# A change to a kernel

A Trainium2 kernel in raw Bass for eight cores. Each change is traced through the code before it is run; then its result is given, and at the end why.

## The reference

~~~python
import jax, jax.numpy as jnp
from jax import lax
import numpy as np
D_MODEL = 2048
BATCH = 8
SEQ = 2048
DEPTH = 1
CHUNK = 64
SUB_CHUNK = 16
N_SUB = CHUNK // SUB_CHUNK
A_HEADS = 8
A_HEAD_DIM = 128
A_WIDTH = A_HEADS * A_HEAD_DIM
B_HEADS = 4
B_KEY_DIM = 128
B_VAL_DIM = 256
B_KEY_WIDTH = B_HEADS * B_KEY_DIM
B_VAL_WIDTH = B_HEADS * B_VAL_DIM
GK_RANK = 16
GATE_LOGIT_NORMALIZER = 16.0
IN_WIDTH = 4 * A_WIDTH + 2 * B_KEY_WIDTH + 2 * B_VAL_WIDTH + GK_RANK + 2 * D_MODEL
FFN_HIDDEN = -(-(8 * D_MODEL) // (3 * 256)) * 256
N_MOD = 6
EPS = 1e-6
kernel_name = "hgrn2_gla_parallel_hybrid_adaln"
def _in_split_points():
    sizes = [A_WIDTH] * 4 + [B_KEY_WIDTH] * 2 + [B_VAL_WIDTH] * 2 + [GK_RANK, D_MODEL, D_MODEL]
    return [int(v) for v in np.cumsum(sizes)[:-1]]
def rmsnorm(x, w):
    x32 = x.astype(jnp.float32)
    y = x32 * lax.rsqrt(jnp.mean(x32 * x32, axis=-1, keepdims=True) + EPS)
    return (y * w.astype(jnp.float32)).astype(x.dtype)
def to_heads(t, n_heads):
    b, s, hd = t.shape
    return t.reshape(b, s, n_heads, hd // n_heads).transpose(0, 2, 1, 3)
def gated_head_rmsnorm(o, gate, w):
    b, h, t, dv = o.shape
    y = o * lax.rsqrt(jnp.mean(o * o, axis=-1, keepdims=True) + EPS) * w.astype(jnp.float32)
    y = y.transpose(0, 2, 1, 3).reshape(b, t, h * dv)
    return (y * jax.nn.silu(gate.astype(jnp.float32))).astype(gate.dtype)
def chunked_gated_linear_recurrence(q, k, v, g):
    out_dtype = v.dtype
    q, k, v, g = (t.astype(jnp.float32) for t in (q, k, v, g))
    bsz, nh, seq, dk = q.shape
    dv = v.shape[-1]
    nc = seq // CHUNK
    def to_chunks(t):
        return t.reshape(bsz, nh, nc, CHUNK, t.shape[-1]).transpose(2, 0, 1, 3, 4)
    sub_idx = jnp.arange(CHUNK) // SUB_CHUNK
    mask_off = sub_idx[None, :] < jnp.arange(N_SUB)[:, None]
    mask_diag = jnp.tril(jnp.ones((SUB_CHUNK, SUB_CHUNK), dtype=bool))
    eye_sub = jnp.eye(N_SUB, dtype=jnp.float32)
    def step(state, inp):
        qc, kc, vc, gc = inp
        b = jnp.cumsum(gc, axis=2)
        o_inter = jnp.einsum('bhid,bhde->bhie', qc * jnp.exp(b), state)
        bs = b.reshape(bsz, nh, N_SUB, SUB_CHUNK, dk)
        qs = qc.reshape(bsz, nh, N_SUB, SUB_CHUNK, dk)
        ks = kc.reshape(bsz, nh, N_SUB, SUB_CHUNK, dk)
        ref = jnp.concatenate([jnp.zeros_like(bs[:, :, :1, -1]), bs[:, :, :-1, -1]], axis=2)
        q_off = qs * jnp.exp(bs - ref[:, :, :, None, :])
        expo_off = jnp.where(mask_off[None, None, :, :, None],
                             ref[:, :, :, None, :] - b[:, :, None, :, :], -jnp.inf)
        k_off = kc[:, :, None] * jnp.exp(expo_off)
        a_off = jnp.einsum('bhsid,bhsjd->bhsij', q_off, k_off)
        expo_d = jnp.where(mask_diag[None, None, None, :, :, None],
                           bs[:, :, :, :, None, :] - bs[:, :, :, None, :, :], -jnp.inf)
        a_diag = jnp.sum(qs[:, :, :, :, None, :] * ks[:, :, :, None, :, :] * jnp.exp(expo_d), axis=-1)
        a_diag = jnp.einsum('bhsij,sr->bhsirj', a_diag, eye_sub).reshape(bsz, nh, N_SUB, SUB_CHUNK, CHUNK)
        attn = a_off + a_diag
        o_intra = jnp.einsum('bhsij,bhje->bhsie', attn, vc).reshape(bsz, nh, CHUNK, dv)
        b_last = b[:, :, -1]
        k_dec = kc * jnp.exp(b_last[:, :, None, :] - b)
        new_state = jnp.exp(b_last)[..., None] * state + jnp.einsum('bhjd,bhje->bhde', k_dec, vc)
        return new_state, o_inter + o_intra
    state0 = jnp.zeros((bsz, nh, dk, dv), jnp.float32)
    _, o = lax.scan(step, state0, (to_chunks(q), to_chunks(k), to_chunks(v), to_chunks(g)))
    o = o.transpose(1, 2, 0, 3, 4).reshape(bsz, nh, seq, dv)
    return o.astype(out_dtype) if out_dtype != jnp.float32 else o
def hybrid_mixer(h, lower_bound, w_in, w_gk2, b_gk2, a_norm_w, b_norm_w, w_up_a, w_up_b, w_o):
    proj = h @ w_in
    (qa, fa, ia, ga, qb, kb, vb, gb, gk_low, ma, mb) = jnp.split(proj, _in_split_points(), axis=-1)
    f = lower_bound + (1.0 - lower_bound) * jax.nn.sigmoid(fa.astype(jnp.float32))
    o_a = chunked_gated_linear_recurrence(
        to_heads(jax.nn.silu(qa), A_HEADS), to_heads(1.0 - f, A_HEADS),
        to_heads(ia, A_HEADS), to_heads(jnp.log(f), A_HEADS))
    y_a = gated_head_rmsnorm(o_a.astype(jnp.float32), ga, a_norm_w)
    gk = jax.nn.log_sigmoid((gk_low @ w_gk2 + b_gk2).astype(jnp.float32)) / GATE_LOGIT_NORMALIZER
    o_b = chunked_gated_linear_recurrence(
        to_heads(qb, B_HEADS) * (B_KEY_DIM ** -0.5), to_heads(kb, B_HEADS),
        to_heads(vb, B_HEADS), to_heads(gk, B_HEADS))
    y_b = gated_head_rmsnorm(o_b.astype(jnp.float32), gb, b_norm_w)
    merged = jax.nn.sigmoid(ma) * (y_a @ w_up_a) + jax.nn.sigmoid(mb) * (y_b @ w_up_b)
    return merged @ w_o
def swiglu(h, w_ffn_in, w_ffn_out):
    gate, up = jnp.split(h @ w_ffn_in, 2, axis=-1)
    return (jax.nn.silu(gate) * up) @ w_ffn_out
def setup_inputs(seed: int = 0) -> dict:
    key = jax.random.key(seed)
    ks = jax.random.split(key, 20)
    D, L = D_MODEL, DEPTH
    def nrm(k, shape, s):
        return jax.random.normal(k, shape, jnp.float32) * s
    return {
        "x": nrm(ks[0], (BATCH, SEQ, D), 1.0),
        "c": nrm(ks[1], (BATCH, D), 1.0),
        "w_ada": nrm(ks[2], (L, D, N_MOD * D), 0.5 * D ** -0.5),
        "b_ada": nrm(ks[3], (L, N_MOD * D), 0.01),
        "norm1_w": 1.0 + nrm(ks[4], (L, D), 0.02),
        "w_in": nrm(ks[5], (L, D, IN_WIDTH), D ** -0.5),
        "w_gk2": nrm(ks[6], (L, GK_RANK, B_KEY_WIDTH), GK_RANK ** -0.5),
        "b_gk2": nrm(ks[7], (L, B_KEY_WIDTH), 0.01),
        "lb_param": nrm(ks[8], (L + 1, A_WIDTH), 0.5),
        "a_norm_w": 1.0 + nrm(ks[9], (L, A_HEAD_DIM), 0.02),
        "b_norm_w": 1.0 + nrm(ks[10], (L, B_VAL_DIM), 0.02),
        "w_up_a": nrm(ks[11], (L, A_WIDTH, D), A_WIDTH ** -0.5),
        "w_up_b": nrm(ks[12], (L, B_VAL_WIDTH, D), B_VAL_WIDTH ** -0.5),
        "w_o": nrm(ks[13], (L, D, D), D ** -0.5),
        "norm2_w": 1.0 + nrm(ks[14], (L, D), 0.02),
        "w_ffn_in": nrm(ks[15], (L, D, 2 * FFN_HIDDEN), D ** -0.5),
        "w_ffn_out": nrm(ks[16], (L, FFN_HIDDEN, D), FFN_HIDDEN ** -0.5),
        "final_norm_w": 1.0 + nrm(ks[17], (D,), 0.02),
    }
def reference(x, c, w_ada, b_ada, norm1_w, w_in, w_gk2, b_gk2, lb_param, a_norm_w, b_norm_w,
              w_up_a, w_up_b, w_o, norm2_w, w_ffn_in, w_ffn_out, final_norm_w):
    lb_all = jnp.cumsum(jax.nn.softmax(lb_param.astype(jnp.float32), axis=0), axis=0)
    cond = jax.nn.silu(c)
    for l in range(DEPTH):
        mod = (cond @ w_ada[l] + b_ada[l])[:, None, :]
        sh1, sc1, gt1, sh2, sc2, gt2 = jnp.split(mod, N_MOD, axis=-1)
        h = rmsnorm(x, norm1_w[l]) * (1.0 + sc1) + sh1
        x = x + gt1 * hybrid_mixer(h, lb_all[l], w_in[l], w_gk2[l], b_gk2[l], a_norm_w[l], b_norm_w[l],
                                   w_up_a[l], w_up_b[l], w_o[l])
        h = rmsnorm(x, norm2_w[l]) * (1.0 + sc2) + sh2
        x = x + gt2 * swiglu(h, w_ffn_in[l], w_ffn_out[l])
    return rmsnorm(x, final_norm_w)
~~~

## The kernel

This version passes the check below. Parts that the changes do not touch are left out, as marked.

~~~python
import numpy as np
import concourse.bass as bass
import concourse.mybir as mybir
from concourse.bass_utils import run_bass_kernel_spmd
from contextlib import ExitStack
F32 = mybir.dt.float32
BF16 = mybir.dt.bfloat16
AF = mybir.ActivationFunctionType
ALU = mybir.AluOpType
D = 2048
T = 2048
ST = 1024
NST = T // ST
EPS = 1e-6
UNIT = 512
KB = 1024
NSLOT = 6
GK = 4
SM_BADA = 0
SM_N1 = 96
SM_N2 = 112
SM_NF = 128
SM_LB0 = 144
SM_LB1 = 152
SM_ANW = 160
SM_BNW = 161
SM_BGK = 163
SM_C = 167
SM_LO = 183
NSM = 184
KA = 10
TABLE = {AF.Tanh: 'S', AF.Silu: 'S', AF.Ln: 'L', AF.Exp: 'L'}
class Tl:
    def __init__(self, base, name, off, ncols, dtype, parts=128, p0=0, keys=None, gran=0):
        self.base, self.name, self.off, self.ncols, self.dtype = base, name, off, ncols, dtype
        self.parts, self.p0, self.fixed, self.gran = parts, p0, keys, gran
# ... lines 37 to 50 left out
        self.keys = keys or tuple((name, unit, u) for u in range(off // unit, (off + size - 1) // unit + 1))
    def cols(self, lo, hi, p0=None, parts=None):
        return Tl(self.base, self.name, self.off + lo * self.esz, hi - lo, self.dtype,
                  self.parts if parts is None else parts, self.p0 if p0 is None else p0, self.fixed, self.gran)
class Key:
    def __init__(self, ap, keys):
        self.ap, self.keys = ap, keys
# ... lines 58 to 60 left out
LAT = {'pe': 0.21, 'act': 0.12, 'dve': 0.10, 'pool': 0.15}
class Graph:
    def __init__(self, nc, es):
        self.nc, self.es = nc, es
        self.eng = {'pe': nc.tensor, 'act': nc.scalar, 'dve': nc.vector, 'pool': nc.gpsimd, 'sp': nc.sync}
        self.ops = []
        self.lastw = {}
        self.readers = {}
        self.K = 0.0
        self.nsem = 0
    def newsem(self, name):
        self.nsem += 1
        return self.es.enter_context(self.nc.semaphore(f"{name}_{self.nsem}"))
    def op(self, eng, fns, reads=(), writes=(), cost=0.2, key=0.0, dsem=None, nbytes=0, table=None, after=(), behind=()):
        o = Op()
        o.idx = len(self.ops)
        o.eng, o.cost, o.dsem, o.nbytes, o.table = eng, cost, dsem, nbytes, table
        o.fns = fns if isinstance(fns, (list, tuple)) else [fns]
        o.key = self.K + key + 1e-6 * o.idx
        preds = {}
        for t in reads:
            for k in t.keys:
                w = self.lastw.get(k)
                if w is not None:
                    preds[w] = 2
        for t in writes:
            for k in t.keys:
                w = self.lastw.get(k)
                if w is not None:
                    preds.setdefault(w, 1)
                for r in self.readers.get(k, ()):
                    preds.setdefault(r, 1)
        for a in after:
            preds.setdefault(a.idx, 1)
        for a in behind:
            preds.setdefault(a.idx, 0)
        preds.pop(o.idx, None)
        for t in reads:
            for k in t.keys:
                self.readers.setdefault(k, []).append(o.idx)
        for t in writes:
            for k in t.keys:
                self.lastw[k] = o.idx
                self.readers[k] = []
        o.preds = preds
        self.ops.append(o)
        return o
# ... lines 108 to 215 left out
def build_nc(trace=None):
    nc = bass.Bass("TRN2", target_bir_lowering=False)
    def din(name, shape):
        return nc.dram_tensor(name, list(shape), F32, kind="ExternalInput").ap()
    xT = din("xT", [16, 128, T])
# ... lines 221 to 232 left out
    w_fi_d = din("w_fi_l", [88, 128, 2048])
    w_fo_d = din("w_fo_l", [16, 128, 5632])
    outT = nc.dram_tensor("outT", [16, 128, T], F32, kind="ExternalOutput").ap()
    with ExitStack() as es:
        g = Graph(nc, es)
        SBb = es.enter_context(nc.sbuf_tensor("SB", [128, 207 * KB // 4], F32))
        PSb = [es.enter_context(nc.psum_tensor(f"PS{i}", [128, 512], F32)) for i in range(8)]
        def sb(off, n, dt, parts=128):
            return Tl(SBb, 'SB', off, n, dt, parts)
        def bank(i, dt=F32):
            return Tl(PSb[i], 'PS', 0, 512 if dt == F32 else 1024, dt, keys=(('PS', i),))
        o = 0
        def const(n, dt, gran=0):
            nonlocal o
            t = Tl(SBb, 'SB', o, n, dt, gran=gran)
            if gran:
                t = Tl(SBb, 'SB', o, n, dt, keys=None, gran=gran)
            o += (n * t.esz + 63) // 64 * 64
            return t
# ... lines 252 to 264 left out
        mod = const(96, F32, gran=4)
        a1 = const(16, F32, gran=4)
        a2 = const(16, F32, gran=4)
# ... lines 268 to 276 left out
        WOF = 16 * KB
        HT = 44 * KB
        MG = 76 * KB
        Y = 108 * KB
        Z = 140 * KB
        def ring(off, n, cols, dt):
            esz = 2 if dt == BF16 else 4
            tiles = [sb(off + i * cols * esz, cols, dt) for i in range(n)]
            st = [0]
            def nxt():
                st[0] += 1
                return tiles[(st[0] - 1) % n]
            return nxt
        hT = [sb(HT + 2 * KB * k, 1024, BF16) for k in range(16)]
        mg = [sb(MG + 2 * KB * k, 1024, BF16) for k in range(16)]
# ... lines 292 to 318 left out
        def dbank():
            dpos[0] += 1
            return dring[(dpos[0] - 1) % len(dring)]
        def sbank():
            spos[0] += 1
            return 4 + (spos[0] - 1) % 4
        wsem = [g.newsem("w") for _ in range(NSLOT)]
        wpos = [0]
        def isap(x):
            return isinstance(x, Tl)
        def act(out, in_, func, bias=None, scale=None, key=0.0):
            kw = {}
            if bias is not None:
                kw['bias'] = bias.ap if isap(bias) else bias
            if scale is not None:
                kw['scale'] = scale.ap if isap(scale) else scale
            aps = [x for x in (bias, scale) if isap(x)]
            n = in_.ncols
            cost = 0.19 + n * 0.000833 + 0.09 * len(aps)
            return g.op('act', lambda e: e.activation(out=out.ap, in_=in_.ap, func=func, **kw), reads=[in_] + aps,
                 writes=[out], cost=cost, key=key, table=TABLE.get(func))
        def tt(out, in0, in1, op, key=0.0, in1ap=None, outap=None, in0ap=None):
            return g.op('dve', lambda e: e.tensor_tensor(out=outap if outap is not None else out.ap,
                                                  in0=in0ap if in0ap is not None else in0.ap,
                                                  in1=in1ap if in1ap is not None else in1.ap, op=op),
                 reads=[in0, in1], writes=[out], cost=0.155 + in0.ncols * 0.00104, key=key)
        def padd(out, in0, in1, key=0.0):
            g.op('pool', lambda e: e.tensor_tensor(out=out.ap, in0=in0.ap, in1=in1.ap, op=ALU.add),
                 reads=[in0, in1], writes=[out], cost=0.3 + in0.ncols * 0.0027, key=key)
        def ts(out, in0, s1, s2, op0, op1, key=0.0):
            aps = [x for x in (s1, s2) if isap(x)]
            v1 = s1.ap if isap(s1) else s1
            v2 = s2.ap if isap(s2) else s2
            g.op('dve', lambda e: e.tensor_scalar(out=out.ap, in0=in0.ap, scalar1=v1, scalar2=v2, op0=op0, op1=op1),
                 reads=[in0] + aps, writes=[out], cost=0.16 + in0.ncols * 0.00052 + 0.05 * len(aps), key=key)
        def stt(out, in0, s, in1, op0, op1, key=0.0, accum=None):
            aps = [s] if isap(s) else []
            v = s.ap if isap(s) else s
            kw = {'accum_out': accum.ap} if accum is not None else {}
            return g.op('dve', lambda e: e.scalar_tensor_tensor(out=out.ap, in0=in0.ap, scalar=v, in1=in1.ap, op0=op0, op1=op1, **kw),
                 reads=[in0, in1] + aps, writes=[out] + ([accum] if accum is not None else []),
                 cost=0.2 + in0.ncols * 0.00104 + (0.1 if accum is not None else 0), key=key)
        def copy(out, in_, key=0.0, eng='dve', outap=None, inap=None, n=None):
            n = in_.ncols if n is None else n
            if eng == 'dve':
                f = 0.00052 if in_.name == 'SB' else 0.00104
                g.op('dve', lambda e: e.tensor_copy(out=outap if outap is not None else out.ap,
                                                    in_=inap if inap is not None else in_.ap),
                     reads=[in_], writes=[out], cost=0.155 + n * f, key=key)
            else:
                act(out, in_, AF.Copy, key=key)
        def dma(q, out, in_, sem, reads=(), writes=(), nbytes=0, key=0.0, after=(), behind=()):
            oa = out.ap if hasattr(out, 'keys') else out
            ia = in_.ap if hasattr(in_, 'keys') else in_
            return g.op(q, lambda e: e.dma_start(out=oa, in_=ia), reads=list(reads), writes=list(writes), dsem=sem,
                        nbytes=nbytes, cost=0.6, key=key, after=after, behind=behind)
        def memset(t, v):
            g.op('dve', lambda e: e.memset(t.ap, v), writes=[t], cost=0.1 + t.ncols * 0.001)
        def mm(fns, reads, writes, cost, key=0.0):
            g.op('pe', fns, reads=reads, writes=writes, cost=cost, key=key)
        hold = []
        def wload(src, ncols, key=0.0, after=()):
            i = wpos[0] % NSLOT
            wpos[0] += 1
            t = sb(WOF + i * 4096, ncols, BF16)
            full = sb(WOF + i * 4096, 2048, BF16)
            dma('pool', t, src, wsem[i], writes=[full], nbytes=128 * ncols * 4, key=key - 20.0, after=list(after) + hold)
            return t
        def H(t, hf):
            if isinstance(hf, tuple):
                return t.cols(hf[0], hf[0] + hf[1])
            return t.cols(hf * 512, hf * 512 + 512)
        def width(hf):
            return hf[1] if isinstance(hf, tuple) else 512
        def dense_half(w, acts, hf, evac, gk=GK):
            nk = len(acts)
            n = width(hf)
            p = bank(dbank()).cols(0, n)
            for k0 in range(0, nk, gk):
                ks = range(k0, min(nk, k0 + gk))
                fns = [(lambda e, k=k: e.matmul(p.ap, w.ap[:, k * 128:(k + 1) * 128], H(acts[k], hf).ap,
                                                start=(k == 0), stop=(k == nk - 1))) for k in ks]
                mm(fns, [w] + [H(acts[k], hf) for k in ks], [p], 0.000421 * n * len(ks))
                g.K += 0.000421 * n * len(ks)
            evac(hf, p)
        def dense(src, acts, evac, gk=GK):
            w = wload(src, len(acts) * 128)
            for hf in range(2):
                dense_half(w, acts, hf, evac, gk)
        xsem = [g.newsem("x") for _ in range(16)]
        osem = [[g.newsem("o") for _ in range(16)] for _ in range(2)]
        csem = [g.newsem("c") for _ in range(10)]
        qsem = [g.newsem("q") for _ in range(11)]
        tsem = [g.newsem("t") for _ in range(3)]
        psem = [g.newsem("p") for _ in range(8)]
        cond = sb(40 * KB, 2048, BF16)
        c_row = sb(MG + 24 * KB, 2048, F32, parts=1)
        onesr = sb(206 * KB, 128, F32, parts=1)
        memset(onesr, 1.0)
        dma('sp', c_row, c_d[0:1, :], csem[1], writes=[c_row], nbytes=1 << 13, key=-900)
        dma('sp', smalls, smalls_d[:, :], csem[0], writes=[smalls], nbytes=1 << 16, key=-900)
        for j in range(4):
# ... lines 421 to 427 left out
        for t_ in persA + persB:
            memset(t_, 0.0)
        for t_, c_ in ((cm64, 64), (cm128, 128)):
            memset(t_, 1.0)
            g.op('dve', lambda e, t_=t_, c_=c_: e.memset(t_.ap.rearrange("p (n c) -> p n c", c=c_)[:, :, 0:1], 0.0),
                 writes=[t_], cost=0.1)
        def sm(c0, n=1):
            return smalls.cols(c0, c0 + n)
        tt(lbt, sm(SM_LB0, 8), sm(SM_LB1, 8), ALU.subtract)
        act(lbt, lbt, AF.Tanh, scale=0.5)
# ... lines 438 to 441 left out
        ts(bsc1, sm(SM_BADA + 16, 16), 1.0, None, ALU.add, ALU.bypass)
        def col(t, i):
            return t.cols(i, i + 1)
        def ada_chunk(m, w, key):
            stt(w, w, 1.0, cond, ALU.mult, ALU.mult, accum=col(modr, m), key=key)
        def norm_finish(acc, rs, hf):
            accs = acc if isinstance(acc, list) else [acc]
            p = bank(sbank()).cols(0, width(hf))
            mm([lambda e, n=n, a=a: e.matmul(p.ap, onesD.ap, H(a, hf).ap, start=(n == 0), stop=(n == len(accs) - 1))
                for n, a in enumerate(accs)], [onesD] + [H(a, hf) for a in accs], [p], 0.0018 * width(hf) * len(accs))
            act(H(rs, hf), p, AF.Ln, bias=EPS)
            act(H(rs, hf), H(rs, hf), AF.Exp, scale=-0.5)
# ... lines 454 to 463 left out
        def phaseA_first():
# ... lines 465 to 472 left out
            xl = [dma('sp', xall[k], xT[k, :, 0:ST], xsem[k], writes=[xall[k]], nbytes=1 << 19, key=-500) for k in range(16)]
# ... lines 474 to 489 left out
            KB_ = 16 - KA
# ... lines 491 to 509 left out
            pq = []
            def startload(name, kk, src):
                ncols = src.shape[-1]
                if name == 'v0':
# ... lines 514 to 579 left out
        def chunks(kcs, kk, banks):
            for kc in kcs:
                for n_ in firsts:
                    w = startw[n_, kk][0][0]
                    for hf in range(2):
                        p = banks[n_][hf]
                        mm([lambda e, p=p, w=w, hf=hf, kc=kc, n_=n_: e.matmul(
                            p.ap, w.ap[:, (kc - kcs[0]) * 128:(kc - kcs[0] + 1) * 128], H(hT[kc], hf).ap,
                            start=(kc == 0 or n_ == 'g0' and kc == KA), stop=(kc == 15 or n_ == 'g0' and kc == KA - 1))], [w, H(hT[kc], hf)] + ([p] if kc else []), [p], 0.2154, key=-100 - g.K)
        def done_w():
            if dring[0] != 6:
                return
            for n_ in early:
                if (n_, 0) in startw and n_ not in made:
                    made.add(n_)
                    for hf in range(2):
                        dense_half(startw[n_, 0][0][0], hT[0:KA], hf, lambda hf, p, n_=n_: copy(H(parts[n_], hf), p, eng='act'))
            for n_ in ('v0', 'v1'):
                l_ = startw.get((n_, 2), [])
                if n_ not in made and len(l_) == (KA + 3) // 4:
                    made.add(n_)
                    vgroup(int(n_[1]), parts[n_], l_)
        def phaseA_next(s, step):
            tok0 = s * ST
            if step < 16:
                k = step
                if k == 0:
                    phaseA_next.q = ring(HT + 8 * KB, 3, 1024, F32)
                    phaseA_next.x = ring(HT + 20 * KB, 2, 1024, F32)
                    phaseA_next.xi = 0
                x = phaseA_next.x()
                dma('sp', x, xT[k, :, tok0:tok0 + ST], psem[k % 2], writes=[x], nbytes=1 << 19)
                acc = sb(HT + 28 * KB, 1024, F32)
                q = phaseA_next.q() if k else acc
                act(q, x, AF.Square, key=8)
                if k:
                    tt(acc, acc, q, ALU.add, key=8)
                return
            k = step - 16
            rs = sb(202 * KB, 1024, F32)
            if k == 0:
                for hf in range(2):
                    norm_finish(sb(HT + 28 * KB, 1024, F32), rs, hf)
            xs = [sb(HT + 24 * KB, 1024, F32), sb(HT + 28 * KB, 1024, F32)]
            for hf in range(2):
                if k < 12:
                    x = H(xs[k % 2], hf)
                else:
                    x = sb(206 * KB, 256, F32)
                if k < 12:
                    dma('sp', x, xT[k, :, tok0 + hf * 512: tok0 + hf * 512 + 512], psem[2 + (k % 2) * 2 + hf], writes=[x], nbytes=1 << 18)
                    tt(x, x, H(rs, hf), ALU.mult, key=8)
                    act(H(hT[k], hf), x, AF.Identity, bias=col(mod, k), scale=col(a1, k), key=8)
                else:
                    for qt in range(2):
                        c0 = hf * 512 + qt * 256
                        dma('sp', x, xT[k, :, tok0 + c0: tok0 + c0 + 256], csem[9], writes=[x], nbytes=1 << 17)
                        tt(x, x, rs.cols(c0, c0 + 256), ALU.mult, key=8)
                        act(hT[k].cols(c0, c0 + 256), x, AF.Identity, bias=col(mod, k), scale=col(a1, k), key=8)
        class Hd:
            pass
        def rr(t, c):
            return t.ap.rearrange("p (n t) -> p n t", t=c)
        def scan(dst, src, mask):
            g.op('dve', lambda e: e.tensor_tensor_scan(out=dst.ap, data0=mask.ap, data1=src.ap, initial=0.0,
                                                       op0=ALU.mult, op1=ALU.add),
                 reads=[mask, src], writes=[dst], cost=1.22)
        def kdec(h, hf, eb, C):
            n = 512 // C
            b0, b1 = H(h.B0, hf), H(h.B1, hf)
            tt(b1, b0, eb, ALU.mult, outap=rr(b1, C), in0ap=rr(b0, C),
               in1ap=rr(eb, C)[:, :, C - 1:C].broadcast_to([128, n, C]))
            e_ = h.ebl.cols(hf * n, hf * n + n)
            copy(e_, eb, outap=e_.ap.rearrange("p (n o) -> p n o", o=1), inap=rr(eb, C)[:, :, C - 1:C], n=n)
        hcount = [0]
        def newhead(ne):
            h = Hd()
            h.B0, h.B1, h.B2, h.B5 = r_B0(), r_B1(), r_B2(), r_B5()
            h.B4 = [r_B4() for _ in range(ne)]
            h.ebl = ebl_t[hcount[0] % 3]
            h.n = hcount[0]
            hcount[0] += 1
            return h
        def vgroup(gi, part=None, ws=None):
            first = ws is not None
            if part is None:
                ws = [(wload(w_v_d[gi * 4 + i], 2048), (i, 0, 4)) for i in range(4)]
            elif not first:
                ws = [(wload(w_v_d[gi * 4 + i][:, j0 * 512:2048], 2048 - j0 * 512), (i, j0, 4))
                      for i in range(KA // 4, 4) for j0 in (max(0, KA - 4 * i),)]
            k0, k1 = 4 * ws[0][1][0] + ws[0][1][1], 4 * ws[-1][1][0] + ws[-1][1][2] - 1
            vt = r_v[gi % 2]
            for tb in range(8):
                p = bank(dbank())
                c_ = (tb * 512, tb * 512 + 512)
                for w, (i, j0, j1) in ws:
                    fns = [(lambda e, w=w, i=i, j=j, j0=j0, p=p, tb=tb: e.matmul(
                        p.ap, hT[4 * i + j].ap[:, tb * 128:(tb + 1) * 128], w.ap[:, (j - j0) * 512:(j - j0 + 1) * 512],
                        start=(4 * i + j == k0), stop=(4 * i + j == k1))) for j in range(j0, j1)]
                    mm(fns, [w] + [hT[4 * i + j].cols(tb * 128, tb * 128 + 128) for j in range(j0, j1)], [p], 0.2154 * len(fns))
                    g.K += 0.2154 * len(fns)
                if first:
                    copy(part.cols(*c_), p, eng='act')
                elif part is None:
                    copy(vt.cols(*c_), p)
                else:
                    tt(vt.cols(*c_), p, part.cols(*c_), ALU.add)
            return vt
# ... lines 688 to 699 left out
            def ev_q(hf, p):
                q = r_sq()
                act(q, p, AF.Silu)
                stt(H(h.B2, hf), q, col(nbeta, i), ebs[hf], ALU.mult, ALU.mult)
            def ev_g(hf, p):
                act(H(h.B4[0], hf), p, AF.Silu)
# ... lines 706 to 720 left out
            dma('sp', wgk2, wgk2_d[:, :], csem[7], writes=[wgk2], nbytes=1 << 18, key=-30, after=after)
# ... lines 722 to 732 left out
        def frontB(i, h):
            ebs, enbs = {}, {}
            for hf in range(2):
                p = bank(dbank())
                mm([lambda e, p=p, hf=hf, w_=w_, n_=n_: e.matmul(p.ap, w_.ap[:, i * 128:(i + 1) * 128], gkl[hf].ap,
                                                                 start=(n_ == 0), stop=(n_ == 1))
                    for n_, w_ in enumerate((wg_hi, wg_lo))], [wg_hi, wg_lo, gkl[hf]], [p], 0.43)
                b, eb, enb = r_b(), r_eb(), r_enb()
                act(b, p, AF.Exp, bias=col(nbgk, i), scale=-1.0)
                act(b, b, AF.Ln, bias=1.0)
                scan(b, b, cm128)
                act(eb, b, AF.Exp, scale=-1.0 / 16.0)
                act(enb, b, AF.Exp, scale=1.0 / 16.0)
                ebs[hf], enbs[hf] = eb, enb
            def ev_k(hf, p):
                tt(H(h.B0, hf), p, enbs[hf], ALU.mult)
                kdec(h, hf, ebs[hf], 128)
            def ev_q(hf, p):
                stt(H(h.B2, hf), p, 128.0 ** -0.5, ebs[hf], ALU.mult, ALU.mult)
            dense(w_in_d[36 + i], hT, ev_k)
            dense(w_in_d[32 + i], hT, ev_q)
            for ec in range(2):
                dense(w_in_d[48 + 2 * i + ec], hT, lambda hf, p, ec=ec: act(H(h.B4[ec], hf), p, AF.Silu))
        scount = [0, 0]
        def tail(h, C, dv, vt, vcol, pers, nw, ychunks):
# ... lines 758 to 763 left out
            def stile(c):
                return r_S[(scount[0] + c // gs) % 3].cols((c % gs) * dv, (c % gs) * dv + dv)
            def sbf(c):
                return r_Sbf[(scount[1] + c // gs) % 4].cols((c % gs) * dv, (c % gs) * dv + dv)
            N = 2 * nch
# ... lines 769 to 835 left out
        ada_todo = []
        def ada_some(n):
            for _ in range(n):
                if ada_todo:
                    m = ada_todo.pop(0)
                    ada_chunk(m, wload(w_ada_d[m - 2 * KA], 2048), 4.0)
                    blk = m // 16
                    tt(col(mod, m), col(modr, m), sm(SM_BADA + m), ALU.add, key=4.0)
                    if blk == 2:
                        ts(col(gt1h, m - 32), col(mod, m), 0.5, None, ALU.mult, ALU.bypass, key=4.0)
                    if blk == 4:
                        ts(col(a2, m - 64), col(mod, m), 1.0, sm(SM_N2 + m - 64), ALU.add, ALU.mult, key=4.0)
# ... lines 848 to 850 left out
        for s in range(NST):
# ... lines 852 to 870 left out
            for i in range(4):
# ... lines 872 to 874 left out
                frontB(i, h)
                tail(h, 128, 256, vt, (i % 2) * 256, persB[i], SM_BNW, [yT[8 + 2 * i], yT[9 + 2 * i]])
                if s == 0:
                    ada_some(2)
            c_tha = ring(172 * KB, 2, 512, F32)
            c_thb = ring(176 * KB, 4, 512, F32)
            c_a = ring(184 * KB, 4, 512, F32)
            c_b = ring(192 * KB, 2, 512, F32)
            cst = {}
            def merge_a(fc):
                tha, thb, pa = {}, {}, {}
                cst[fc] = (thb, pa)
                def ev_ma(hf, p):
                    tha[hf] = c_tha()
                    act(tha[hf], p, AF.Tanh, scale=0.5)
                def ev_ua(hf, p):
                    pa[hf] = c_a()
                    stt(pa[hf], tha[hf], 1.0, p, ALU.add, ALU.mult)
                def ev_mb(hf, p):
                    thb[hf] = c_thb()
                    act(thb[hf], p, AF.Tanh, scale=0.5)
                dense(w_in_d[56 + fc], hT, ev_ma)
                dense(w_upa_d[fc], yT[0:8], ev_ua)
                dense(w_in_d[72 + fc], hT, ev_mb)
                if s == 0:
                    ada_some(2)
            mops = {}
            def merge_b(fc):
                thb, pa = cst[fc]
                def ev_ub(hf, p):
                    b_ = c_b()
                    stt(b_, thb[hf], 1.0, p, ALU.add, ALU.mult)
                    mops[fc] = tt(H(mg[fc], hf), pa[hf], b_, ALU.add)
                dense(w_upb_d[fc], yT[8:16], ev_ub)
            merge_a(0)
            for fc in range(16):
                if fc + 1 < 16:
                    merge_a(fc + 1)
                merge_b(fc)
            accD = sb(HT, 1024, F32)
            rsD = sb(HT + 4 * KB, 1024, F32)
            d_q = ring(HT + 8 * KB, 3, 512, F32)
            d_t = ring(HT + 14 * KB, 4, 512, F32)
            def xload(fc):
                dma('sp', xres[fc], xT[fc, :, tok0:tok0 + ST], xsem[fc], writes=[xres[fc]], nbytes=1 << 19, key=-40,
                    after=[mops[4 + fc]] if fc < 8 else ())
            def proj(fc, hfs, w):
                def ev(hf, p):
                    x = H(xres[fc], hf)
                    stt(x, p, col(gt1h, fc), x, ALU.mult, ALU.add)
                    q = d_q() if fc else H(accD, hf)
                    act(q, x, AF.Square)
                    if fc:
                        tt(H(accD, hf), H(accD, hf), q, ALU.add)
                for hf in hfs:
                    dense_half(w, mg, hf, ev)
            def h2half(hf):
                norm_finish(accD, rsD, hf)
                for fc in range(16):
                    t_ = d_t()
                    tt(t_, H(xres[fc], hf), H(rsD, hf), ALU.mult)
                    act(H(mg[fc], hf), t_, AF.Identity, bias=col(mod, 48 + fc), scale=col(a2, fc))
            for fc in range(16):
                xload(fc)
            for fc in range(10):
                proj(fc, (0, 1), wload(w_o_d[fc], 2048))
            def wextra(i, src):
                t = sb(HT + (24 + 4 * i) * KB, 2048, BF16)
                dma('pool', t, src, psem[6 + i], writes=[t], nbytes=1 << 20, key=-20.0)
                return t
            ws = [wextra(i, w_o_d[10 + i]) for i in range(2)] + [wload(w_o_d[fc], 2048) for fc in range(12, 16)]
            for hf in range(2):
                for i in range(6):
                    proj(10 + i, (hf,), ws[i])
                h2half(hf)
            dring[:] = [0, 1, 2, 3, 4, 5]
            dpos[0] = 0
            spos[0] = 2
            actT = [sb(172 * KB + 2 * KB * j, 1024, BF16) for j in range(11)]
            e_sg = ring(194 * KB, 2, 512, F32)
            acc3 = sb(MG + 22 * KB, 1024, F32)
            acc4 = sb(MG, 1024, F32)
            rs3 = sb(MG + 26 * KB, 1024, F32)
            q3 = ring(198 * KB, 4, 512, F32)
            nexta = [0]
            def hidden(j, hc, hfs, wg, wu):
                for hf in hfs:
                    sg = e_sg()
                    dense_half(wg, mg, hf, lambda hf, p: act(sg, p, AF.Silu))
                    dense_half(wu, mg, hf, lambda hf, p: tt(H(actT[j], hf), p, sg, ALU.mult))
            def ffn_out(q, fc, hfs, w):
                def ev(hf, p):
                    x = H(xres[fc], hf)
                    stt(x, p, col(mod, 80 + fc), x, ALU.mult, ALU.add)
                    if q == 3 and s + 1 < NST:
                        t_ = q3() if fc else H(acc3, hf)
                        act(t_, x, AF.Square)
                        if fc:
                            tt(H(acc3, hf), H(acc3, hf), t_, ALU.add)
                    elif q == 3:
                        a_ = H((acc3, acc4)[fc % 2], hf)
                        t_ = q3().cols(0, width(hf)) if fc > 1 else a_
                        act(t_, x, AF.Square)
                        act(x, x, AF.Copy, scale=sm(SM_NF + fc), key=2.5)
                        if fc > 1:
                            (padd if fc % 2 else lambda o_, a, b: tt(o_, a, b, ALU.add))(a_, a_, t_)
                for hf in hfs:
                    dense_half(w, actT, hf, ev)
            def final(hf, late):
# ... lines 984 to 993 left out
                for f0 in ((4, 12, 0, 8) if n == 512 else (12, 0, 4, 8)):
# ... lines 995 to 998 left out
                    g.op('pool' if pl else 'dve',
                         lambda e, base=base, rsb=rsb: e.tensor_tensor(out=base, in0=base, in1=rsb, op=ALU.mult),
                         reads=xs + [H(rs3, hf)], writes=xs, cost=0.155 + 4 * n * (0.0027 if pl else 0.00104), key=late)
                    dma('sp', outT[f0:f0 + 4, :, tok0 + c0:tok0 + c0 + n].rearrange("f p t -> p f t"), base,
                        osm[f0], reads=xs, nbytes=512 * n * 4, key=late)
            for q in range(4):
                if q == 3 and s + 1 == NST:
                    wq = []
                    for fc in range(11):
                        wq.append(sb(HT + 2816 * fc, 1408, BF16))
                        dma('pool', wq[fc], w_fo_d[fc, :, q * 1408:(q + 1) * 1408], qsem[fc], writes=[wq[fc]],
                            nbytes=128 * 1408 * 4, key=12.0 * fc)
                for j in range(11):
                    hc = q * 11 + j
                    if q == 0 and j == 0:
                        w6 = [wload(w_fi_d[0], 2048), wload(w_fi_d[44], 2048)]
                        w6 += [wextra(0, w_fi_d[1]), wextra(1, w_fi_d[45])]
                        w6 += [wload(w_fi_d[2], 2048), wload(w_fi_d[46], 2048)]
                        for hf in range(2):
                            for i in range(3):
                                hidden(i, i, (hf,), w6[2 * i], w6[2 * i + 1])
                    elif q > 0 or j > 2:
                        wg, wu = wload(w_fi_d[hc], 2048), wload(w_fi_d[44 + hc], 2048)
                        hidden(j, hc, (0, 1), wg, wu)
                    if s == 0 and q == 0:
                        ada_some(2 if j in (3, 5, 7) else 1)
                    if s + 1 < NST and q > 0 and nexta[0] < 32:
                        phaseA_next(s + 1, nexta[0])
                        nexta[0] += 1
                if q == 3 and s + 1 == NST:
                    wq += [wload(w_fo_d[fc, :, q * 1408:(q + 1) * 1408], 1408) for fc in range(11, 16)]
                src = [w_fo_d[fc, :, q * 1408:(q + 1) * 1408] for fc in range(16)]
                if q < 3:
                    for fc in range(16):
                        ffn_out(q, fc, (0, 1), wload(src[fc], 1408))
                elif s + 1 < NST:
                    for fc in range(10):
                        ffn_out(q, fc, (0, 1), wload(src[fc], 1408))
                    ws = []
                    for i in range(2):
                        ws.append(sb(MG + 4 * i * KB, 1408, BF16))
                        dma('pool', ws[i], src[10 + i], qsem[i], writes=[ws[i]], nbytes=128 * 1408 * 4, key=-20.0)
                    ws += [wload(src[fc], 1408) for fc in range(12, 16)]
                    for hf in range(2):
                        for i in range(6):
                            ffn_out(q, 10 + i, (hf,), ws[i])
                        final(hf, 2.0 + 6.0 * hf)
                else:
# ... lines 1047 to 1055 left out
        for s_, v in dcount.items():
            if known['sp'].get(s_, 0) < v:
                g.eng['sp'].wait_ge(s_, v)
        if trace is not None:
            trace.append(g)
        print("model us:", round(g.span, 1), "ops:", len(g.ops), "instructions:", g.ninst, "sems:", g.nsem)
    return nc
def _colchunks(W):
    K, N = W.shape
    return np.ascontiguousarray(W.reshape(K // 128, 128, N // 128, 128).transpose(2, 1, 0, 3)).reshape(N // 128, 128, (K // 128) * 128)
def _pcol(v):
    return np.ascontiguousarray(v.reshape(-1, 128).T)
def make_consts():
    ident = np.eye(128, dtype=np.float32)
    j = np.arange(128)[:, None]
    i = np.arange(128)[None, :]
    m64 = ((j // 64 == i // 64) & (j <= i)).astype(np.float32)
    m128 = (j <= i).astype(np.float32)
    return np.concatenate([ident, m64, m128], axis=1)
def prep_inputs(x, c, w_ada, b_ada, norm1_w, w_in, w_gk2, b_gk2, lb_param, a_norm_w, b_norm_w,
# ... lines 1076 to 1085 left out
    wgk2 = np.tile(f(w_gk2)[0], (8, 1))
# ... lines 1087 to 1124 left out
_NC_CACHE = {}
# ... lines 1126 to 1136 left out
~~~

## The check

Each version is built for the chip and then run in the instruction-level simulator with its race detector on. The run must end, and the outputs must be finite and agree with the reference within bounds. A version can fail by a data race, a semaphore race, a deadlock, NaN or inf, wrong values, a read of memory that it has not written, or a refusal by the build. The simulator fills memory that was never written with NaN and refuses most reads of bytes that still belong to an earlier tile.

## Change 1, to the kernel above

~~~diff
--- before.py
+++ after.py
@@ -342,6 +342,9 @@
                                                   in0=in0ap if in0ap is not None else in0.ap,
                                                   in1=in1ap if in1ap is not None else in1.ap, op=op),
                  reads=[in0, in1], writes=[out], cost=0.155 + in0.ncols * 0.00104, key=key)
+        def hsum(out, in0, in1, op, key=0.0):
+            g.op('dve', lambda e: e.tensor_tensor(out=out.ap, in0=in0.ap, in1=in1.ap, op=op),
+                 reads=[in0, in1], writes=[out], cost=0.155 + in0.ncols * 0.00053, key=key)
         def padd(out, in0, in1, key=0.0):
             g.op('pool', lambda e: e.tensor_tensor(out=out.ap, in0=in0.ap, in1=in1.ap, op=ALU.add),
                  reads=[in0, in1], writes=[out], cost=0.3 + in0.ncols * 0.0027, key=key)
@@ -385,6 +388,8 @@
             dma('pool', t, src, wsem[i], writes=[full], nbytes=128 * ncols * 4, key=key - 20.0, after=list(after) + hold)
             return t
         def H(t, hf):
+            if isinstance(t, tuple):
+                return t[hf]
             if isinstance(hf, tuple):
                 return t.cols(hf[0], hf[0] + hf[1])
             return t.cols(hf * 512, hf * 512 + 512)
@@ -409,6 +414,7 @@
         osem = [[g.newsem("o") for _ in range(16)] for _ in range(2)]
         csem = [g.newsem("c") for _ in range(10)]
         qsem = [g.newsem("q") for _ in range(11)]
+        rsem = [g.newsem("r") for _ in range(7)]
         tsem = [g.newsem("t") for _ in range(3)]
         psem = [g.newsem("p") for _ in range(8)]
         cond = sb(40 * KB, 2048, BF16)
@@ -599,43 +605,29 @@
                 if n_ not in made and len(l_) == (KA + 3) // 4:
                     made.add(n_)
                     vgroup(int(n_[1]), parts[n_], l_)
-        def phaseA_next(s, step):
-            tok0 = s * ST
-            if step < 16:
-                k = step
-                if k == 0:
-                    phaseA_next.q = ring(HT + 8 * KB, 3, 1024, F32)
-                    phaseA_next.x = ring(HT + 20 * KB, 2, 1024, F32)
-                    phaseA_next.xi = 0
-                x = phaseA_next.x()
-                dma('sp', x, xT[k, :, tok0:tok0 + ST], psem[k % 2], writes=[x], nbytes=1 << 19)
-                acc = sb(HT + 28 * KB, 1024, F32)
-                q = phaseA_next.q() if k else acc
+        accN = sb(104 * KB, 1024, F32)
+        rsN = sb(40 * KB, 1024, F32)
+        n_s = ring(100 * KB, 2, 512, F32)
+        n_x = ring(76 * KB, 3, 1024, F32)
+        npos = [0]
+        def stats_next(s, k):
+            for hf in range(2):
+                x = n_s()
+                c0 = s * ST + hf * 512
+                dma('sp', x, xT[k, :, c0:c0 + 512], psem[npos[0] % 2], writes=[x], nbytes=1 << 18)
+                npos[0] += 1
+                q = x if k else H(accN, hf)
                 act(q, x, AF.Square, key=8)
                 if k:
-                    tt(acc, acc, q, ALU.add, key=8)
-                return
-            k = step - 16
-            rs = sb(202 * KB, 1024, F32)
+                    tt(H(accN, hf), H(accN, hf), q, ALU.add, key=8)
+        def apply_next(s, k):
             if k == 0:
                 for hf in range(2):
-                    norm_finish(sb(HT + 28 * KB, 1024, F32), rs, hf)
-            xs = [sb(HT + 24 * KB, 1024, F32), sb(HT + 28 * KB, 1024, F32)]
-            for hf in range(2):
-                if k < 12:
-                    x = H(xs[k % 2], hf)
-                else:
-                    x = sb(206 * KB, 256, F32)
-                if k < 12:
-                    dma('sp', x, xT[k, :, tok0 + hf * 512: tok0 + hf * 512 + 512], psem[2 + (k % 2) * 2 + hf], writes=[x], nbytes=1 << 18)
-                    tt(x, x, H(rs, hf), ALU.mult, key=8)
-                    act(H(hT[k], hf), x, AF.Identity, bias=col(mod, k), scale=col(a1, k), key=8)
-                else:
-                    for qt in range(2):
-                        c0 = hf * 512 + qt * 256
-                        dma('sp', x, xT[k, :, tok0 + c0: tok0 + c0 + 256], csem[9], writes=[x], nbytes=1 << 17)
-                        tt(x, x, rs.cols(c0, c0 + 256), ALU.mult, key=8)
-                        act(hT[k].cols(c0, c0 + 256), x, AF.Identity, bias=col(mod, k), scale=col(a1, k), key=8)
+                    norm_finish(accN, rsN, hf)
+            x = n_x()
+            dma('sp', x, xT[k, :, s * ST:s * ST + ST], psem[2 + k % 3], writes=[x], nbytes=1 << 19, key=-8)
+            tt(x, x, rsN, ALU.mult)
+            act(hT[k], x, AF.Identity, bias=col(mod, k), scale=col(a1, k))
         class Hd:
             pass
         def rr(t, c):
@@ -875,7 +867,7 @@
                 frontB(i, h)
                 tail(h, 128, 256, vt, (i % 2) * 256, persB[i], SM_BNW, [yT[8 + 2 * i], yT[9 + 2 * i]])
                 if s == 0:
-                    ada_some(2)
+                    ada_some(3)
             c_tha = ring(172 * KB, 2, 512, F32)
             c_thb = ring(176 * KB, 4, 512, F32)
             c_a = ring(184 * KB, 4, 512, F32)
@@ -911,10 +903,14 @@
                 if fc + 1 < 16:
                     merge_a(fc + 1)
                 merge_b(fc)
-            accD = sb(HT, 1024, F32)
-            rsD = sb(HT + 4 * KB, 1024, F32)
-            d_q = ring(HT + 8 * KB, 3, 512, F32)
-            d_t = ring(HT + 14 * KB, 4, 512, F32)
+            accD = sb(HT + 16 * KB, 1024, F32)
+            rsD = sb(HT + 20 * KB, 1024, F32)
+            d_q = ring(186 * KB, 3, 512, F32)
+            d_t = ring(HT + 24 * KB, 4, 512, F32)
+            B11, B21, T1, T2, B22, T3, T4 = [sb(HT + 8 * KB * i, 4096, BF16) for i in range(7)]
+            def ck(t, k, n=1):
+                return t.cols(512 * k, 512 * (k + n))
+            h2 = [(ck(B11, k), ck(T3, k)) for k in range(8)] + [(ck(B21, k), ck(B22, k)) for k in range(8)]
             def xload(fc):
                 dma('sp', xres[fc], xT[fc, :, tok0:tok0 + ST], xsem[fc], writes=[xres[fc]], nbytes=1 << 19, key=-40,
                     after=[mops[4 + fc]] if fc < 8 else ())
@@ -933,14 +929,25 @@
                 for fc in range(16):
                     t_ = d_t()
                     tt(t_, H(xres[fc], hf), H(rsD, hf), ALU.mult)
-                    act(H(mg[fc], hf), t_, AF.Identity, bias=col(mod, 48 + fc), scale=col(a2, fc))
+                    act(H(h2[fc], hf), t_, AF.Identity, bias=col(mod, 48 + fc), scale=col(a2, fc))
+            def h2sums():
+                for o_, a, b, op in ((T1, T3, B11, ALU.subtract), (T2, B22, T1, ALU.subtract),
+                                     (T4, B21, T2, ALU.subtract), (T3, B22, T3, ALU.subtract)):
+                    for k in range(0, 8, 4):
+                        hsum(ck(o_, k, 4), ck(a, k, 4), ck(b, k, 4), op)
             for fc in range(16):
                 xload(fc)
             for fc in range(10):
                 proj(fc, (0, 1), wload(w_o_d[fc], 2048))
+                if s == 0 and fc < 8:
+                    ada_some(1)
             def wextra(i, src):
-                t = sb(HT + (24 + 4 * i) * KB, 2048, BF16)
+                t = sb((196 + 4 * i) * KB, 2048, BF16)
                 dma('pool', t, src, psem[6 + i], writes=[t], nbytes=1 << 20, key=-20.0)
+                return t
+            def wfirst(off, i, src):
+                t = sb(off * KB, 2048, BF16)
+                dma('pool', t, src, rsem[i], writes=[t], nbytes=1 << 20, key=-20.0)
                 return t
             ws = [wextra(i, w_o_d[10 + i]) for i in range(2)] + [wload(w_o_d[fc], 2048) for fc in range(12, 16)]
             for hf in range(2):
@@ -951,17 +958,55 @@
             dpos[0] = 0
             spos[0] = 2
             actT = [sb(172 * KB + 2 * KB * j, 1024, BF16) for j in range(11)]
-            e_sg = ring(194 * KB, 2, 512, F32)
-            acc3 = sb(MG + 22 * KB, 1024, F32)
+            sg2 = [sb(194 * KB, 512, F32), sb(204 * KB, 512, F32)]
+            acc3 = sb(MG + (22 if s + 1 < NST else 8) * KB, 1024, F32)
             acc4 = sb(MG, 1024, F32)
-            rs3 = sb(MG + 26 * KB, 1024, F32)
+            rs3 = sb(MG + (26 if s + 1 < NST else 12) * KB, 1024, F32)
             q3 = ring(198 * KB, 4, 512, F32)
             nexta = [0]
             def hidden(j, hc, hfs, wg, wu):
                 for hf in hfs:
-                    sg = e_sg()
-                    dense_half(wg, mg, hf, lambda hf, p: act(sg, p, AF.Silu))
-                    dense_half(wu, mg, hf, lambda hf, p: tt(H(actT[j], hf), p, sg, ALU.mult))
+                    sg = sg2[hf]
+                    dense_half(wg, h2, hf, lambda hf, p: act(sg, p, AF.Silu))
+                    dense_half(wu, h2, hf, lambda hf, p: tt(H(actT[j], hf), p, sg, ALU.mult))
+            wpairs = [0]
+            def product(p, w, t, first):
+                for k0 in range(0, 8, GK):
+                    fns = [(lambda e, k=k: e.matmul(p.ap, w.ap[:, k * 128:(k + 1) * 128], ck(t, k).ap,
+                                                    start=(first and k == 0), stop=(k == 7), skip_group_check=True))
+                           for k in range(k0, k0 + GK)]
+                    mm(fns, [w.cols(k0 * 128, (k0 + GK) * 128), ck(t, k0, GK)] + ([] if first and k0 == 0 else [p]), [p],
+                       0.2154 * GK)
+                    g.K += 0.2154 * GK
+            def hidden_pair(j, hc):
+                n = wpairs[0] % 2
+                wpairs[0] += 1
+                a1_, a2_ = [wfirst(16 + 8 * n + 4 * i, 2 * n + i, w_fi_d[44 * i + hc]) for i in range(2)]
+                a11, a12, a21, a22 = [w.cols(c, c + 1024) for w in (a1_, a2_) for c in (0, 1024)]
+                s1, s2, s4 = [sb((32 + 6 * n + 2 * i) * KB, 1024, BF16) for i in range(3)]
+                x, y, z = [bank(3 * n + i) for i in range(3)]
+                u1, u2, u5 = [sb((194 + 6 * n + 2 * i) * KB, 512, F32) for i in range(3)]
+                hsum(s1, a21, a22, ALU.add)
+                hsum(s2, s1, a11, ALU.subtract)
+                hsum(a21, a11, a21, ALU.subtract)
+                hsum(s4, a12, s2, ALU.subtract)
+                product(x, a11, B11, True)
+                act(u1, x, AF.Copy)
+                product(y, a12, B21, True)
+                tt(u1, y, u1, ALU.add)
+                act(u1, u1, AF.Silu)
+                product(z, s1, T1, True)
+                act(u5, z, AF.Copy)
+                product(x, s2, T2, False)
+                act(u2, x, AF.Copy)
+                product(z, s4, B22, False)
+                tt(u2, z, u2, ALU.add)
+                act(u2, u2, AF.Silu)
+                product(x, a21, T3, False)
+                tt(u5, x, u5, ALU.add)
+                tt(H(actT[j], 1), u5, u2, ALU.mult)
+                product(x, a22, T4, False)
+                tt(H(actT[j], 0), x, u1, ALU.mult)
             def ffn_out(q, fc, hfs, w):
                 def ev(hf, p):
                     x = H(xres[fc], hf)
@@ -1005,25 +1050,23 @@
                 if q == 3 and s + 1 == NST:
                     wq = []
                     for fc in range(11):
-                        wq.append(sb(HT + 2816 * fc, 1408, BF16))
+                        wq.append(sb(100 * KB + 2816 * fc if fc < 2 else HT + 2816 * (fc - 2), 1408, BF16))
                         dma('pool', wq[fc], w_fo_d[fc, :, q * 1408:(q + 1) * 1408], qsem[fc], writes=[wq[fc]],
                             nbytes=128 * 1408 * 4, key=12.0 * fc)
                 for j in range(11):
                     hc = q * 11 + j
                     if q == 0 and j == 0:
-                        w6 = [wload(w_fi_d[0], 2048), wload(w_fi_d[44], 2048)]
-                        w6 += [wextra(0, w_fi_d[1]), wextra(1, w_fi_d[45])]
-                        w6 += [wload(w_fi_d[2], 2048), wload(w_fi_d[46], 2048)]
+                        w6 = [wextra(0, w_fi_d[0]), wextra(1, w_fi_d[44])]
+                        w6 += [wfirst(32, 4, w_fi_d[1]), wfirst(36, 5, w_fi_d[45])]
+                        w6 += [wfirst(40, 6, w_fi_d[2]), wfirst(28, 3, w_fi_d[46])]
                         for hf in range(2):
                             for i in range(3):
                                 hidden(i, i, (hf,), w6[2 * i], w6[2 * i + 1])
+                        h2sums()
                     elif q > 0 or j > 2:
-                        wg, wu = wload(w_fi_d[hc], 2048), wload(w_fi_d[44 + hc], 2048)
-                        hidden(j, hc, (0, 1), wg, wu)
-                    if s == 0 and q == 0:
-                        ada_some(2 if j in (3, 5, 7) else 1)
-                    if s + 1 < NST and q > 0 and nexta[0] < 32:
-                        phaseA_next(s + 1, nexta[0])
+                        hidden_pair(j, hc)
+                    if s + 1 < NST and q > 0 and nexta[0] < 16:
+                        stats_next(s + 1, nexta[0])
                         nexta[0] += 1
                 if q == 3 and s + 1 == NST:
                     wq += [wload(w_fo_d[fc, :, q * 1408:(q + 1) * 1408], 1408) for fc in range(11, 16)]
@@ -1034,9 +1077,12 @@
                 elif s + 1 < NST:
                     for fc in range(10):
                         ffn_out(q, fc, (0, 1), wload(src[fc], 1408))
+                        apply_next(s + 1, fc)
+                    for fc in range(10, 16):
+                        apply_next(s + 1, fc)
                     ws = []
                     for i in range(2):
-                        ws.append(sb(MG + 4 * i * KB, 1408, BF16))
+                        ws.append(sb(MG + (12 + 4 * i) * KB, 1408, BF16))
                         dma('pool', ws[i], src[10 + i], qsem[i], writes=[ws[i]], nbytes=128 * 1408 * 4, key=-20.0)
                     ws += [wload(src[fc], 1408) for fc in range(12, 16)]
                     for hf in range(2):
~~~

### Trace

1. The hunks, in order.
- `hsum`: a DVE `tensor_tensor`.
- `H` accepts a tuple.
- `rsem`: 7 new semaphores.
- `phaseA_next` becomes `stats_next` and `apply_next`. They use accN at 104K, rsN at 40K, n_s at 100..104K and n_x at 76..88K, with psem 0..4.
- `ada_some(3)` per B head, plus 8 calls in the proj loop. The calls in q == 0 are removed.
- accD, rsD, d_q and d_t move. Seven 8 KB tiles start at HT, and `h2` replaces `mg` as the FFN input. `h2sums` is added.
- `wextra` moves to 196K/200K, and `wfirst` is added.
- sg2 replaces e_sg. acc3 and rs3 move for the last s.
- `product` and `hidden_pair` use banks 0..5.
- `wq` is placed at 100K for fc < 2, and otherwise at HT.
- The FFN loop and the `ws` offsets change.

2. Algebra of `hidden_pair`. The first w_fi tile gives a11 and a12 (gate, k chunks 0..7 and 8..15), and the second gives a21 and a22 (up). `h2` puts chunks 0..7 in B11 (half 0) and T3 (half 1), and chunks 8..15 in B21 and B22.
`h2sums` gives T1 = B12-B11, T2 = B22-T1, T4 = B21-T2 and T3 = B22-B12. The weights give s1 = a21+a22, s2 = s1-a11, a21 := a11-a21 and s4 = a12-s2.
Bank x holds a11·B11, then adds s2·T2, a21·T3 and a22·T4. Half 0 of gate is x's first product plus y. Half 1 of gate is (P1+P6)+(P5+P3). Up half 1 is x after P7 plus u5, and up half 0 is x after P4. This is the Winograd form with T4's sign turned, so every sign agrees.

3. Does `start=False` after a `stop=True` accumulate? P1's `start` sets the bits of all 512 columns of x. The Trainium skill's PSUM page says last_mm has no observable effect and that engine reads leave the bits alone. No other bank user stands between in program order: `stats_next` takes no bank. For n = 0 the banks are 0,1,2, and for n = 1 they are 3,4,5. `act(u1, x, AF.Copy)` reads x before `product(x, s2, T2, False)` writes it, and the bank key ('PS', i) orders them. ACT and DVE reads of x are separated by PE writes, so they do not collide.

4. Operands. `hsum` is bf16 from SBUF to SBUF on DVE. `tt(u1, y, u1)` has one PSUM input. Both are legal.

5. DMA semaphores. n_s has two slots and uses `psem[npos[0] % 2]`, both stepping together. n_x has three slots and uses `psem[2 + k % 3]`. wfirst(16+8n+4i) uses rsem[2n+i]. The extra call `wfirst(28, 3, ...)` names slot 28K, which is n=1, i=1, index 3, so the semaphore agrees. Offsets 32, 36 and 40 use 4, 5 and 6. Each buffer keeps its semaphore, and a new load waits on the readers of the old one through the keys.

6. `wfirst(40, ...)` and s2 at n=1 overwrite cond (40..44K). Is every ada chunk done by then? Printed calls before: 4·2+32+14 = 54. After: 4·3+32+8 = 52. The A-head calls and the initial `ada_todo` are left out, so the total cannot be formed. If m runs from 32 to 95 (64 chunks), the passing code needs at least 10 unseen calls and the new code 12; two per A head would give 16. Left open; no fault is shown.

7. Phase D space. B11 is 44..52K, B21 52..60K, T1 60..68K, T2 68..76K, B22 76..84K, T3 84..92K and T4 92..100K. accD 60..64K, rsD 64..68K and d_t 68..76K lie in T1 and T2, which `h2sums` writes only later. `h2half(0)` writes B11 and B21, where hT is dead. `h2half(1)` writes B22 and T3 over mg[0..7] after both passes of `proj` have read them. This holds.

8. Pair space. Weights take 16..32K. s1, s2 and s4 take 32..38K or 38..44K. u tiles take 194..200K or 200..206K. w6 uses 196..204K, 32..44K and 28..32K, and is consumed before the first pair in program order. The keys order all of it.

9. Next-slice work in s = 0, q > 0. accN at 104..108K and n_s at 100..104K lie above T4. `apply_next` writes hT[k] (44..76K) inside the `ffn_out` loop, after pair j = 10. rsN at 40..44K is above the wload slots 16..40K. acc3 at 98..102K starts after stats are finished. rs3 at 102..106K is written only by `final`, after `norm_finish(accN, ...)`. ws lies at 88K and 92K, clear of n_x. Closed.

10. The last slice, s = 1, q = 3. `wq.append(sb(100 * KB + 2816 * fc if fc < 2 else HT + 2816 * (fc - 2), 1408, BF16))` stands before `for j in range(11)`. wq[0] is at 102400..105216 and wq[1] ends at 108032 bytes, above T4 (102400), so both are free. wq[2] is at 45056..47872. wq[10] is at 45056+22528 = 67584..70400. Together wq[2..10] cover 45056..70400.

11. Who still needs those bytes? B11 is 45056..53248, B21 ends at 61440, T1 ends at 69632, and T2 begins there. In q = 3 the j loop calls `hidden_pair(j, 33 + j)` eleven times. It reads `product(x, a11, B11, True)`, `product(y, a12, B21, True)`, `product(z, s1, T1, True)` and `product(x, s2, T2, False)`. Before the change the FFN read `mg` at 76..108K, so HT was free. `h2` now lies in HT itself.

12. Might the DMA's `key=12.0 * fc` place it after the pairs? `op` records dependencies in call order: the DMA sets `lastw` for these keys, and a later matmul that reads them takes `preds[w] = 2` on the DMA. The pairs are therefore ordered after the load, whatever the key. B11 chunk 0 (512 columns, 1 KB) then holds w_fo_d[2] values. `h2half` runs only before the `q` loop and `h2sums` runs only at q == 0, j == 0, so nothing restores them. The order is complete, so this is no race. The bytes are written, finite bf16 weights, inside the one SB tensor, so there is no NaN and no refused read.

13. Effect. Hidden chunks 33..42 and 43 of s = 1 are computed from output weights in place of B11, B21, T1 and the first 768 bytes of T2. That is a quarter of the FFN hidden width for tokens 1024..2047, added to the output through gt2. Such an error is far larger than rounding.

14. Weighing. The overwrite in steps 10 to 12 is certain on every schedule and follows wholly from printed lines. The ada count stays open but shows no fault. Extra bf16 rounding from the sums is a smaller risk of the same kind. The forecast is a run that ends, with finite outputs that differ from the reference in the second half of the sequence.

Verdict before the run: it gives wrong values (chance of passing: 4 in 100).

### Result

The version gave wrong values.

~~~text
output 0 (8, 2048, 2048): relative error 2.120e-01 (under 2e-2 is asked for); farthest at (1, 1767, 332): -5.716523170471191 for 0.11135774105787277
~~~

## Trying a fix

Steps 10 to 12 found it: `wq[2]` to `wq[10]` replace B11, B21, T1 and the head of T2 before the last eleven pairs. The farthest element, token 1767, lies in that slice; 2.120e-01 is the whole output's error. These nine loads have to follow the pairs.

~~~diff
--- before.py
+++ after.py
@@ -1050,6 +1050,6 @@
                 if q == 3 and s + 1 == NST:
                     wq = []
-                    for fc in range(11):
-                        wq.append(sb(100 * KB + 2816 * fc if fc < 2 else HT + 2816 * (fc - 2), 1408, BF16))
+                    for fc in range(2):
+                        wq.append(sb(100 * KB + 2816 * fc, 1408, BF16))
                         dma('pool', wq[fc], w_fo_d[fc, :, q * 1408:(q + 1) * 1408], qsem[fc], writes=[wq[fc]],
                             nbytes=128 * 1408 * 4, key=12.0 * fc)
@@ -1070,4 +1070,8 @@
                         nexta[0] += 1
                 if q == 3 and s + 1 == NST:
+                    for fc in range(2, 11):
+                        wq.append(sb(HT + 2816 * (fc - 2), 1408, BF16))
+                        dma('pool', wq[fc], w_fo_d[fc, :, q * 1408:(q + 1) * 1408], qsem[fc], writes=[wq[fc]],
+                            nbytes=128 * 1408 * 4, key=-20.0)
                     wq += [wload(w_fo_d[fc, :, q * 1408:(q + 1) * 1408], 1408) for fc in range(11, 16)]
                 src = [w_fo_d[fc, :, q * 1408:(q + 1) * 1408] for fc in range(16)]
~~~

Recorded after the pair loop, the nine loads wait for the pairs' reads through the keys, and the output products still wait for the loads. Addresses, semaphores and the list's order of 16 tiles stay, so space is unchanged. The first two tiles, in 100 to 108 KB, stay early. Remaining risks are the unseen scheduler lines, a second fault masked by the large error, and bf16 rounding of the sums; none is shown by the printed code. Chance of passing: 88 in 100.

The patched version passed the check.

The run confirms that moving the nine loads behind the pair loop gives right values in the simulator; the patched version was not run on a chip. The patch cures the fault: the pairs now read activations. It gives up the early start of those loads, before the last eleven pairs, and keeps the rest of the change. `key=-20.0` was not tested alone. That the output products wait for the loads rests on left-out lines.

## Why change 1 failed

`Graph.op` takes dependencies in call order, so a load called before a read of the same bytes comes first whatever its `key`; the rule is in its `lastw` and `preds` lines. Before the change the same early loads were harmless, because the FFN read `mg`, outside their range. A chip would be harmed too (not run), because the program itself orders the overwrite before the reads.

The trace in hindsight. The forecast before the failing run was right, and step 12, on the offsets of steps 10 and 11, decided it. Step 9 rests partly on left-out lines, since the body of `final` is only partly printed. Step 6 left the ada count open. The failing result does not settle it, but the patched version keeps the same calls and passes, which suggests that the count is sufficient. It also keeps the Winograd signs and the bank use of steps 2 and 3.

To carry over. When a change moves a long-lived operand into a region that was free, list every write into that region that is called between the operand's own write and its last read, and compare byte ranges. In a graph that takes dependencies in call order, such a write replaces the shared bytes before the reads called after it, whatever its priority key.
